# A change to a kernel

A Trainium2 kernel in Tile. Each change is traced through the code before it is run; then its result is given, and at the end why.

## The inputs

From the reference program:

~~~python
D_MODEL = 1024
BATCH = 1
SEQ = 512
DEPTH = 2
D_MIX = D_MODEL
D_S5 = D_MIX // 2
S5_GROUP = 16
S5_GROUPS = D_S5 // S5_GROUP
S5_STATE = 64
DT_MIN = 0.001
DT_MAX = 0.1
D_GLA = D_MIX - D_S5
GLA_HEADS = 4
GLA_DV = D_GLA // GLA_HEADS
GLA_DK = GLA_DV // 2
GLA_KDIM = GLA_HEADS * GLA_DK
GLA_GATE_RANK = 16
GLA_GATE_NORM = 16.0
GLA_CHUNK = 64
D_IN = D_S5 + 2 * GLA_KDIM + 2 * D_GLA + GLA_GATE_RANK
D_FF = 256 * (-(-(8 * D_MODEL) // (3 * 256)))
EPS = 1e-6
kernel_name = "hymba_s5_gla_hybrid_trunk"
_drawn_inputs = setup_inputs
def setup_inputs(seed: int = 0) -> dict:
    key = jax.random.key(seed)
    ks = jax.random.split(key, 22)
    n_idx = jnp.arange(S5_STATE, dtype=jnp.float32)
    lam_im = jnp.broadcast_to(jnp.pi * n_idx, (DEPTH, S5_GROUPS, S5_STATE))
    return {
        'x': _normal(ks[0], (BATCH, SEQ, D_MODEL), 1.0),
        'norm_mix': 1.0 + _normal(ks[1], (DEPTH, D_MODEL), 0.02),
        'w_in': _normal(ks[2], (DEPTH, D_MODEL, D_IN), D_MODEL ** -0.5),
        's5_lam_re': -0.5 + _normal(ks[3], (DEPTH, S5_GROUPS, S5_STATE), 0.01),
        's5_lam_im': lam_im + _normal(ks[4], (DEPTH, S5_GROUPS, S5_STATE), 0.01),
        's5_b_re': _normal(ks[5], (DEPTH, S5_GROUPS, S5_STATE, S5_GROUP), (2 * S5_GROUP) ** -0.5),
        's5_b_im': _normal(ks[6], (DEPTH, S5_GROUPS, S5_STATE, S5_GROUP), (2 * S5_GROUP) ** -0.5),
        's5_c_re': _normal(ks[7], (DEPTH, S5_GROUPS, S5_GROUP, S5_STATE), S5_STATE ** -0.5),
        's5_c_im': _normal(ks[8], (DEPTH, S5_GROUPS, S5_GROUP, S5_STATE), S5_STATE ** -0.5),
        's5_d': _normal(ks[9], (DEPTH, D_S5), 1.0),
        's5_log_step': jax.random.uniform(ks[10], (DEPTH, S5_GROUPS), jnp.float32,
                                          minval=math.log(DT_MIN), maxval=math.log(DT_MAX)),
        's5_w_glu': _normal(ks[11], (DEPTH, D_S5, D_S5), D_S5 ** -0.5),
        's5_b_glu': _normal(ks[12], (DEPTH, D_S5), 0.02),
        's5_out_norm': 1.0 + _normal(ks[13], (DEPTH, D_S5), 0.02),
        'gla_w_gate': _normal(ks[14], (DEPTH, GLA_GATE_RANK, GLA_KDIM), GLA_GATE_RANK ** -0.5),
        'gla_b_gate': _normal(ks[15], (DEPTH, GLA_KDIM), 0.1),
        'gla_out_norm': 1.0 + _normal(ks[16], (DEPTH, D_GLA), 0.02),
        'w_out': _normal(ks[17], (DEPTH, D_MIX, D_MODEL), D_MIX ** -0.5),
        'norm_ffn': 1.0 + _normal(ks[18], (DEPTH, D_MODEL), 0.02),
        'w_ffn_in': _normal(ks[19], (DEPTH, D_MODEL, 2 * D_FF), D_MODEL ** -0.5),
        'w_ffn_out': _normal(ks[20], (DEPTH, D_FF, D_MODEL), D_FF ** -0.5),
        'norm_final': 1.0 + _normal(ks[21], (D_MODEL,), 0.02),
    }
def setup_inputs(seed=0):
    import zlib
    import numpy as np
    out = dict(_drawn_inputs(seed))
    spreads = {}
    factors = {'s5_lam_re': 8.0,
     's5_b_glu': 7.353,
     's5_out_norm': 3.119,
     'gla_out_norm': 5.718,
     'norm_ffn': 3.112,
     'norm_final': 2.749}
    for name, (base, spread) in spreads.items():
        noise = np.random.default_rng([zlib.crc32(name.encode()), seed]).standard_normal(out[name].shape)
        drawn = base * np.exp(spread * noise) if base else spread * noise
        out[name] = __import__('jax').numpy.asarray(drawn.astype(out[name].dtype))
    for name, factor in factors.items():
        out[name] = (out[name] * factor).astype(out[name].dtype)
    return out
~~~

## The kernel

This version passes the check below. Parts that the changes do not touch are left out, as marked.

~~~python
import math
from contextlib import ExitStack
import numpy as np
import concourse.bass as bass
import concourse.tile as tile
from concourse import mybir
from concourse._compat import with_exitstack
F32 = mybir.dt.float32
F32R = mybir.dt.float32r
U32 = mybir.dt.uint32
AF = mybir.ActivationFunctionType
ALU = mybir.AluOpType
P = 128
L = 512
DM = 1024
KD = DM // P
DEPTH = 2
D_IN = 2064
DFF = 2816
NFF = DFF // P
EPS = 1e-6
NCH = 8
TS = 4
CS = 16
NB = 4
UB = 8
WARM = 9
AUXG = (1, 2)
NFULL = KD - 2
HL = L // 2
halfs = (slice(0, HL), slice(HL, L))
FIN_ORDER = (1, 0, 2, 3)
FIN_POOL = ((1, 0),)
FIN_SOLO = ((1, 1),)
FIN_ACT = ((1, 3),)
GLU_MID = 1
NORM_AT = 3
POOL_W = (17,)
FF_PARTS = (3, 4, 5, 5, 5)
O_Q, O_K, O_V, O_G, O_R = 512, 768, 1024, 1536, 2048
SMALL = {}
# ... lines 42 to 48 left out
NSMALL = _off
NHEAD = SMALL["wgate"][0]
NROT = 16 + P // 16
CONST = {}
# ... lines 53 to 56 left out
NCONST = _off
NCST = NCONST - NROT
def ff_plan():
    parts = []
    n0 = 0
    for n in FF_PARTS:
        parts.append(list(range(n0, n0 + n)))
        n0 += n
    return parts
def out_order(kk):
    order = []
    head = [(n, k) for n in range(2) for k in kk[:-1]] + [(n, kk[-1]) for n in range(2)]
    order += head
    for n in range(2, KD):
        order += [(n, k) for k in kk]
    return order
TAIL = [("glu", n) for n in range(4)] + [("s5", n) for n in range(KD)] + [("gla", n) for n in range(KD)]
def block_order():
# ... lines 75 to 84 left out
    for what, n in TAIL:
        if what == "glu":
            order += [("glu", k, n * P) for k in range(4)]
        else:
            order += [("out", 4 * (what == "gla") + k, n * P) for k in range(4)]
    parts = ff_plan()
    def ff_in(j):
        r = []
        for base in (0, DFF):
            r += [("fin", k, base + j * P) for k in range(KD)]
        return r
    for i, part in enumerate(parts):
        order += [b for j in (part if i == 0 else part[1:]) for b in ff_in(j)]
        if i + 1 < len(parts):
            order += ff_in(parts[i + 1][0])
        order += [("fout", k, n * P) for n, k in out_order(part)]
    return order
ORDER = block_order()
BIDX = {b: i for i, b in enumerate(ORDER)}
NUNIT = len(ORDER) // UB
assert NUNIT * UB == len(ORDER) == len(BIDX)
class Weights:
    LOOK = 2
    def __init__(self, tc, pool, src):
        self.tc, self.nc, self.pool, self.src = tc, tc.nc, pool, src
        self.raw, self.split = {}, {}
        self.next_raw = self.next_split = 0
    def load(self, upto):
        while self.next_raw <= min(upto, DEPTH * NUNIT - 1):
            u = self.next_raw
            t = self.pool.tile([P, UB * P], F32, tag="raw", name=f"raw{u}", bufs=2)
            self.raw[u] = t
            self.next_raw += 1
            self.nc.sync.dma_start(t, self.src[u])
    def head(self):
        raw = self.raw.pop(0)
        hi = self.pool.tile([P, UB * P], F32R, tag="whi", name="whi0", bufs=3)
        lo = self.pool.tile([P, UB * P], F32R, tag="wlo", name="wlo0", bufs=3)
        self.split[0] = (hi, lo)
        self.next_split = 1
        for a, b in ((0, 2), (2, 8)):
            s = slice(a * P, b * P)
            self.nc.scalar.copy(hi[:, s], raw[:, s])
            self.nc.vector.tensor_tensor(lo[:, s], raw[:, s], hi[:, s].bitcast(F32), op=ALU.subtract)
            yield
    def ensure(self, u):
        while self.next_split <= min(u + self.LOOK, DEPTH * NUNIT - 1):
            v = self.next_split
            self.load(v + 1)
            raw = self.raw.pop(v)
            hi = self.pool.tile([P, UB * P], F32R, tag="whi", name=f"whi{v}", bufs=3)
            lo = self.pool.tile([P, UB * P], F32R, tag="wlo", name=f"wlo{v}", bufs=3)
            self.nc.scalar.copy(hi, raw)
            with self.tc.high_priority():
                (self.nc.gpsimd if v in POOL_W else self.nc.vector).tensor_tensor(lo, raw, hi.bitcast(F32), op=ALU.subtract)
            self.split[v] = (hi, lo)
            self.next_split += 1
            self.split.pop(v - 6, None)
    def tick(self):
        if self.at % UB == UB - 1:
            self.ensure(self.at // UB + 1)
    def get(self, l, blk, width=1):
        b = BIDX[blk]
        u = l * NUNIT + b // UB
        s = (b % UB) * P
        self.ensure(u)
        self.at = l * NUNIT * UB + b + width - 1
        hi, lo = self.split[u]
        return hi[:, s:s + width * P], lo[:, s:s + width * P]
@with_exitstack
def tile_trunk(
    ctx: ExitStack,
    tc: tile.TileContext,
    xt: bass.AP,
    wst: bass.AP,
    wr: bass.AP,
    small: bass.AP,
    s5l: bass.AP,
    s5bc: bass.AP,
    const: bass.AP,
    out: bass.AP,
):
    nc = tc.nc
    PS = bass.MemoryType.PSUM
    cp = ctx.enter_context(tc.tile_pool(name="cp", bufs=1))
    wp = ctx.enter_context(tc.tile_pool(name="wp", bufs=1))
    ap = ctx.enter_context(tc.tile_pool(name="ap", bufs=1))
    pp = ctx.enter_context(tc.tile_pool(name="pp", bufs=1, space=PS))
    NACT = 47
    def act(name, dt=F32, shape=(P, L)):
        return ap.tile(list(shape), dt, tag="act", name=name, bufs=NACT)
    def psum(name, tag="mm"):
        return pp.tile([P, L], F32, tag=tag, name=name, bufs=4)
    W = Weights(tc, wp, wst)
    xall = cp.tile([P, NHEAD + KD * L], F32, name="xall")
    xT = [xall[:, NHEAD + k * L:NHEAD + (k + 1) * L] for k in range(KD)]
    cst = cp.tile([P, NCST], F32, name="cst")
    sml = [cp.tile([P, NSMALL], F32, name=f"sml{l}") for l in range(DEPTH)]
    lam = cp.tile([P, 3, DEPTH, 16], F32, name="lam")
    cidx_t = cp.tile([P, NROT], F32, name="cidx_t")
    ones = cp.tile([P, P], F32, name="ones")
    bias = cp.tile([P, 4], F32, name="bias")
    b_eps, b_one, b_hpi = bias[:, 0:1], bias[:, 1:2], bias[:, 2:3]
    loaded = [None]
    def table(name):
        if loaded[0] != name:
            nc.scalar.preload_act_table_set(name)
            loaded[0] = name
    GELU = "gelu_apprx_tanh_and_others"
    LNEXP, SILU = "natural_log_exp_and_others", "silu_and_others"
    def startup():
        table(LNEXP)
        raw0 = wp.tile([P, UB * P], F32, tag="raw", name="raw0", bufs=2)
        W.raw[0], W.next_raw = raw0, 1
        def load_x(k0, k1):
            a, b = (NHEAD + k0 * L if k0 else 0), NHEAD + k1 * L
            nc.sync.dma_start(xall[:, a:b], xt[:, a:b])
        def load_w(a, b):
            nc.sync.dma_start(raw0[:, a * P:b * P], wst[0][:, a * P:b * P])
        load_x(0, 1)
        load_w(0, 2)
        load_x(1, 2)
        load_w(2, 8)
        load_x(2, 4)
        W.load(1)
        load_x(4, 6)
        load_x(6, 8)
        nc.sync.dma_start(lam, s5l)
        wr_load(0)
        nc.sync.dma_start(cidx_t, const[:, CONST["cidx"][0]:CONST["cidx"][1]])
        nc.sync.dma_start(sml[0][:, NHEAD:], small[0][:, NHEAD:])
        nc.vector.memset(ones, 1.0)
        warm = psum("warm", "aux")
        for _ in range(WARM):
            nc.tensor.matmul(warm[:, 0:P], ones, ones, start=True, stop=True)
        nc.vector.memset(bias[:, 0:1], EPS)
        nc.vector.memset(bias[:, 1:2], 1.0)
        nc.vector.memset(bias[:, 2:3], math.pi / 2)
    def C(n):
        a, b = CONST[n]
        return cst[:, a:b]
    def S(l, n):
        a, b = SMALL[n]
        if l == 0 and b <= NHEAD:
            return xall[:, a:b]
        return sml[l][:, a:b]
    Wk = cp.tile([P, 16, 2, P], F32, name="Wk")
    Vx = cp.tile([P, 16, 2, TS, 2, 16], F32, name="Vx")
    Tz = cp.tile([P, 16, P], F32, name="Tz")
    cosT = cp.tile([P, 16, P], F32, name="cosT")
    sinT = cp.tile([P, 16, P], F32, name="sinT")
    M, A, SB = ALU.mult, ALU.add, ALU.subtract
    RND = 1.5 * 2.0 ** 23
    NS = DEPTH * 16
    sp = {}
    def prep_small():
        v = nc.vector
        def st(n):
            sp[n] = cp.tile([P, NS], F32, name=f"sp_{n}")
            return sp[n]
        tmp = act("sptmp")
        cnt = [0]
        def tm():
            i = cnt[0] % 16
            cnt[0] += 1
            return tmp[:, NS * i:NS * i + NS]
        def tt(o, a, b, op):
            v.tensor_tensor(o, a, b, op=op)
        lr, li, ls = (lam[:, i].rearrange("p a b -> p (a b)") for i in range(3))
        step, dl, th, mag = tm(), tm(), tm(), tm()
        mag4 = st("mag4")
        nc.scalar.activation(step, ls, AF.Exp)
        tt(dl, lr, step, M)
        tt(th, li, step, M)
        nc.scalar.activation(mag, dl, AF.Exp)
        nc.scalar.activation(mag4, dl, AF.Exp, scale=float(TS))
        kk, r0, ab, sn, cs = tm(), tm(), tm(), tm(), tm()
        v.tensor_scalar(kk, th, 1.0 / (2 * math.pi), RND, op0=M, op1=A)
        v.tensor_scalar(kk, kk, -RND, None, op0=A)
        c1 = 6.28125
        c2 = float(np.float32(np.round((2 * math.pi - c1) * 2.0 ** 22) / 2.0 ** 22))
        c3 = 2 * math.pi - c1 - c2
        v.scalar_tensor_tensor(r0, kk, -c1, th, op0=M, op1=A)
        v.scalar_tensor_tensor(r0, kk, -c2, r0, op0=M, op1=A)
        v.scalar_tensor_tensor(r0, kk, -c3, r0, op0=M, op1=A)
        PIF = 3.1415925
        v.tensor_scalar(r0, r0, PIF, -PIF, op0=ALU.min, op1=ALU.max)
        rho, rk, rhi, rlo = tm(), tm(), st("rhi"), st("rlo")
        v.tensor_scalar(rho, r0, TS / (2 * math.pi), None, op0=M)
        v.tensor_scalar(rk, rho, RND, -RND, op0=A, op1=A)
        tt(rho, rho, rk, SB)
        v.tensor_scalar(rhi, rho, 192.0, -192.0, op0=A, op1=A)
# ... lines 277 to 301 left out
        def cmul(n, x, y):
            r, i = st(f"a{n}r"), st(f"a{n}i")
            xr, xi, yr, yi = sp[f"a{x}r"], sp[f"a{x}i"], sp[f"a{y}r"], sp[f"a{y}i"]
            tt(r, xr, yr, M)
            tt(t1, xi, yi, M)
            tt(r, r, t1, SB)
            tt(i, xr, yi, M)
            tt(t1, xi, yr, M)
            tt(i, i, t1, A)
# ... lines 311 to 314 left out
    def bcast(a, shape, axis):
        return a.unsqueeze(axis).to_broadcast(list(shape))
    def spv(n, l):
        return sp[n][:, 16 * l:16 * l + 16]
    g3 = [P, 16, 16]
    def v3(t, i=0):
        return t[:, 256 * i:256 * i + 256].rearrange("p (a b) -> p a b", a=16)
    def v4(t):
        return t.rearrange("p (a b) -> p a b", a=4)
    def prep_load(l, blks=None):
        bcs = []
        for i in range(2):
            t = act(f"bc{l}{i}")
            nc.sync.dma_start(t, s5bc[l][:, 2 * i:2 * i + 2].rearrange("p a b -> p (a b)"))
            bcs.append(t)
        return bcs, *(blks or blocks(l))
    def blocks(l):
        return zeros(f"bk{l}"), zeros(f"ck{l}")
    def zeros(name):
        r = []
        for i in range(2):
            t = act(f"{name}{i}")
            nc.gpsimd.memset(t, 0.0)
            r.append(t)
        return r
    def blk4(t):
        return t.rearrange("p (a b c) -> p a b c", a=16, b=2)
    def cplx(e, l, xr, xi, yr, yi, dst_r, dst_i, conj=False):
        ta, tb = act(f"pt{l}"), act(f"pt{l}")
        u = [v3(ta, 0), v3(ta, 1), v3(tb, 0), v3(tb, 1)]
# ... lines 345 to 348 left out
        for o, a, b in dst_r(u[0], u[1]):
            e.tensor_tensor(o, a, b, op=A if conj else SB)
        for o, a, b in dst_i(u[2], u[3]):
            if conj:
                e.tensor_tensor(o, b, a, op=SB)
            else:
                e.tensor_tensor(o, a, b, op=A)
    def halves(t):
        def f(a, b):
            return [
                (t[64 * g:64 * g + 64, :, g, :], a[64 * g:64 * g + 64], b[64 * g:64 * g + 64])
                for g in range(2)
            ]
        return f
    def prep_w(l, e, pl):
# ... lines 364 to 373 left out
        def to_w(t, part, d):
            for q in range(4):
                nc.vector.transpose(
                    Wk[32 * d:32 * d + 32, :, part, 32 * q:32 * q + 32], t[32 * q:32 * q + 32]
                )
        def flat(t):
            return t.rearrange("p a b -> p (a b)")
# ... lines 381 to 385 left out
        for n in (2, 3, 1):
            w = ws[n]
            for t in w:
                nc.gpsimd.memset(t, 0.0)
            if n > 1:
                cplx(nc.gpsimd, l, bbr, bbi, spv(f"a{n}r", l), spv(f"a{n}i", l),
                     halves(blk4(w[0])), halves(blk4(w[1])))
        to_w(bk[0], 0, 3)
# ... lines 394 to 402 left out
    def prep_v(l, e, pl):
# ... lines 404 to 410 left out
        for n in (1, 2, 3, 4):
            cplx(e, l, cr, nci, spv(f"a{n}r", l), spv(f"a{n}i", l),
                 halves(Vx[:, :, 0, n - 1]), halves(Vx[:, :, 1, n - 1]), conj=True)
            yield
        idd = act(f"idd{l}")
# ... lines 416 to 423 left out
        ps = psum(f"kt{l}", "aux")
        for j in range(4):
            c = slice(j * P, j * P + 32), slice(j * P + 32, (j + 1) * P)
            for part in range(2):
                for b in range(NB):
                    pr = 4 * b + j
                    q = slice(32 * pr, 32 * pr + 32)
                    nc.tensor.matmul(
                        ps[32 * b:32 * b + 32, c[0]], bk[part][:, q], ck[part][:, q],
                        start=(part == 0), stop=(part == 1),
                    )
            for part in range(2):
                for b in range(NB):
                    pr = 4 * b + j
                    nc.tensor.matmul(
                        ps[32 * b:32 * b + 32, c[1]], bk[part][:, 32 * pr:32 * pr + 32],
                        Vx[:, pr, part, 0:3].rearrange("p a b c -> p (a b c)"),
# ... lines 441 to 457 left out
        def v16(t):
            return t[:, 0:16 * NROT].rearrange("p (a b) -> p a b", a=16)
        cidx = bcast(cidx_t, sh, 1)
        f, k, g = act(f"rf{l}"), act(f"rk{l}"), act(f"rg{l}")
        v = nc.vector
        n = 16 * NROT
        v.tensor_tensor(v16(f), cidx, bcast(sp["rhi"][:, sl], sh, 2), op=M)
        v.tensor_scalar(k[:, 0:n], f[:, 0:n], RND, -RND, op0=A, op1=A)
        v.tensor_tensor(f[:, 0:n], f[:, 0:n], k[:, 0:n], op=SB)
        v.tensor_tensor(v16(g), cidx, bcast(sp["rlo"][:, sl], sh, 2), op=M)
        v.tensor_tensor(f[:, 0:n], f[:, 0:n], g[:, 0:n], op=A)
        v.tensor_scalar(k[:, 0:n], f[:, 0:n], RND, -RND, op0=A, op1=A)
        v.tensor_tensor(f[:, 0:n], f[:, 0:n], k[:, 0:n], op=SB)
        yield
        table(SILU)
        nc.scalar.activation(k[:, 0:n], f[:, 0:n], AF.Abs)
        nc.scalar.activation(g[:, 0:n], f[:, 0:n], AF.Sin, scale=6.283185)
        nc.scalar.activation(k[:, 0:n], k[:, 0:n], AF.Sin, scale=-6.283185, bias=b_hpi)
        yield
        for b in range(NB):
            so = slice(4 * b, 4 * b + 4)
            full = [P, 4, P // 16, 16]
            def fine(t):
                return v16(t)[:, so, 0:16].unsqueeze(2).to_broadcast(full)
            def coarse(t):
                return v16(t)[:, so, 16:NROT].unsqueeze(3).to_broadcast(full)
            def tv(t):
                return t.rearrange("p a (x y) -> p a x y", y=16)
            t = act(f"rt{l}{b}")
            tw = t.rearrange("p (a x y) -> p a x y", a=4, y=16)
            co, si = tv(cosT[:, so]), tv(sinT[:, so])
            e.tensor_tensor(co, coarse(k), fine(k), op=M)
            e.tensor_tensor(tw, coarse(g), fine(g), op=M)
            e.tensor_tensor(co, co, tw, op=SB)
            e.tensor_tensor(si, coarse(g), fine(k), op=M)
            e.tensor_tensor(tw, coarse(k), fine(g), op=M)
            e.tensor_tensor(si, si, tw, op=A)
            yield
    def mm3(ps, whi, wlo, xh, xl, start, stop):
        nc.tensor.matmul(ps, whi, xh, start=start, stop=False)
        nc.tensor.matmul(ps, whi, xl, start=False, stop=False)
        nc.tensor.matmul(ps, wlo, xh, start=False, stop=stop)
    def split(name, src, gain=None, eng=nc.vector):
        hi, lo = act(name + "h", F32R), act(name + "l", F32R)
        if gain is None:
            nc.scalar.copy(hi, src)
            eng.tensor_tensor(lo, src, hi.bitcast(F32), op=ALU.subtract)
        else:
            nc.scalar.activation(hi, src, AF.Copy, scale=gain)
            nc.vector.scalar_tensor_tensor(
                lo, src, gain, hi.bitcast(F32), op0=ALU.mult, op1=ALU.subtract
            )
        return hi, lo
    class SumSq:
        def __init__(self, name):
            self.acc, self.name, self.eng = None, name, nc.gpsimd
        def add(self, src, scale=1.0):
            t = act(f"sq_{self.name}")
            nc.scalar.activation(t, src, AF.Square, scale=scale)
            if self.acc is None:
                self.acc = t
            else:
                self.eng.tensor_tensor(self.acc, self.acc, t, op=ALU.add)
    def rstd_of(sq, n, name, sq2=None):
        ps = psum(f"ss_{name}", "aux")
        nc.tensor.matmul(ps, ones, sq, start=True, stop=sq2 is None)
        if sq2 is not None:
            nc.tensor.matmul(ps, ones, sq2, start=False, stop=True)
        r = act(f"rs_{name}")
        table(LNEXP)
        nc.scalar.activation(r, ps, AF.Ln, scale=1.0 / n, bias=b_eps)
        nc.scalar.activation(r, r, AF.Exp, scale=-0.5)
        return r
    class XPrep:
        def __init__(self, l, which):
            self.h, self.l, self.gain = {}, {}, S(l, which)
            self.ss = SumSq(f"x{l}{which}")
        def split(self, k):
            self.h[k], self.l[k] = split(f"x{k}", xT[k], self.gain[:, k:k + 1])
        def add(self, k):
            self.split(k)
            self.ss.add(xT[k])
    wrs, wraw = {}, {}
    def wr_load(l):
        wraw[l] = act(f"wrr{l}", F32, (P, KD, 16))
        nc.sync.dma_start(wraw[l], wr[l])
    def r_weights(l):
        raw = wraw.pop(l)
        t = wrs[l] = cp.tile([P, KD, 32], F32, tag="wrs", name=f"wrs{l}")
        nc.gpsimd.memset(t[:, :, 16:32], 0.0)
        nc.vector.tensor_tensor(t[:, :, 0:16], raw, bcast(S(l, "nmix"), [P, KD, 16], 2), op=M)
    def ntc(t):
        return t.rearrange("p (n t c) -> p n t c", n=NCH, t=TS)
    def nct(t):
        return t.rearrange("p (n c t) -> p n t c", n=NCH, t=TS)
    def mix(l, xp, nxt, bg):
        def dense(blkf, name, tag="mm", at=None):
            ps = psum(name, tag)
            for k in range(KD):
                hi, lo = W.get(l, blkf(k))
                mm3(ps, hi, lo, xp.h[k], xp.l[k], k == 0, k == KD - 1)
                if at and k in at:
                    at[k]()
            W.tick()
            flush()
            return ps
        late = []
        region = ExitStack()
        def flush():
            while late:
                late.pop(0)()
        wr_s = wrs[l]
        R = {}
        def norm():
            rstd = R["rstd"] = rstd_of(xp.ss.acc, DM, f"mix{l}")
            pt = psum(f"rc{l}", "aux")
            for m in range(4):
                nc.tensor.matmul(
                    pt[:, m:m + 1], xp.ss.acc[:, m * P:(m + 1) * P], ones[:, 0:1],
                    start=True, stop=True,
                )
            rcol = R["rcol"] = cp.tile([P, 4], F32, tag="rcol", name=f"rcol{l}")
            table(LNEXP)
            nc.scalar.activation(rcol, pt[:, 0:4], AF.Ln, scale=1.0 / DM, bias=b_eps)
            nc.scalar.activation(rcol, rcol, AF.Exp, scale=-1.0)
        def unit_rows():
            rU = R["rU"] = act(f"rU{l}", F32, (P, P))
            rv = ntc(R["rstd"])
            for t in range(TS):
                h = slice(32 * t, 32 * t + 32)
                nc.vector.tensor_copy(rU[h].rearrange("p (n c) -> p n c", n=NCH), rv[h, :, t, :])
        U = {}
        def pair(b0, b1, name):
            ps = [psum(f"{name}{i}") for i in range(2)]
            for i, k in [(i, k) for k in range(KD) for i in range(2)]:
                hi, lo = W.get(l, (b0, b1)[i](k))
                mm3(ps[i], hi, lo, xp.h[k], xp.l[k], k == 0, k == KD - 1)
            return ps
        def u_pair():
            ps = pair(lambda k: ("in", k, 0), lambda k: ("in", k, P), f"u{l}")
            r_tile()
            def stats():
                norm()
                with tc.high_priority():
                    nc.vector.tensor_tensor(R["r"], R["psr"], R["rstd"], op=M)
                unit_rows()
                if l == 0:
                    bg()
                u_evac(0, ps[0])
                W.LOOK = 2
            if l == 0:
                W.LOOK = 1
            ps2 = dense(lambda k: ("in", k, 2 * P), f"u{l}2", at={NORM_AT: stats})
            gate_a(0)
            gate_a(1)
            u_copy(1, ps[1])
            gate_c(0)
            gate_c(1)
            u_scale(1)
            u_evac(2, ps2)
        def u_tile(b, mid=None):
            ps = dense(lambda k: ("in", k, b * P), f"u{l}{b}")
            if mid is not None:
                mid()
            u_copy(b, ps)
            if l == 0:
                bg()
            u_scale(b)
        def u_evac(b, ps):
            u_copy(b, ps)
            u_scale(b)
        def u_scale(b):
            nc.vector.tensor_tensor(U[b], U[b], bcast(R["rU"], [P, 4, P], 1), op=M)
        def u_copy(b, ps):
            u = act(f"U{l}{b}", F32, (P, 4, P))
            pv = ntc(ps)
            for j in range(4):
                for t in range(TS):
                    nc.scalar.copy(
                        u[32 * t:32 * t + 32, j].rearrange("p (n c) -> p n c", n=NCH),
                        pv[32 * j:32 * j + 32, :, t, :],
                    )
            U[b] = u
        def r_tile():
            psr = R["psr"] = psum(f"r{l}")
            for k0 in (0, 4):
                for j in range(4):
                    k = k0 + j
                    nc.tensor.matmul(
                        psr[32 * j:32 * j + 32], wr_s[:, k], xT[k], start=(k0 == 0), stop=(k0 == 4),
                    )
            R["r"] = act(f"rsb{l}")
        E, dec, qd, ki, ke = {}, {}, {}, {}, {}
        cums = {}
        def gate_a(hp):
            ps = psum(f"gt{l}{hp}", "aux")
            a = SMALL["wgate"][0] + hp * P
            nc.tensor.matmul(ps, sml[l][:, a:a + P], R["r"], start=True, stop=True)
            bg_ = S(l, "bgate")[:, hp:hp + 1]
            ab, mn = act(f"ab{l}{hp}"), act(f"mn{l}{hp}")
# ... lines 658 to 664 left out
        def gate_c(hp):
            ab, mn = cums[hp]
            cum = ab
            with tc.high_priority():
                nc.vector.tensor_tensor(mn, mn, ab, op=SB)
                nc.vector.tensor_tensor_scan(cum, C("reset"), mn, 0.0, M, A)
                cv = cum.rearrange("p (n s) -> p n s", n=NCH)
                nc.vector.tensor_tensor(
                    mn.rearrange("p (n s) -> p n s", n=NCH), cv[:, :, 63:64].to_broadcast([P, NCH, 64]), cv,
                    op=SB,
                )
        def gate_b(hp):
            cum, mn = cums.pop(hp)
            e, ei, ee = act(f"E{l}{hp}"), act(f"Ei{l}{hp}"), act(f"Ee{l}{hp}")
            table(LNEXP)
            nc.scalar.activation(ntc(e), nct(cum), AF.Exp, scale=1.0 / 16)
            nc.scalar.activation(ntc(ei), nct(cum), AF.Exp, scale=-1.0 / 16)
            nc.scalar.activation(ntc(ee), nct(mn), AF.Exp, scale=1.0 / 16)
            d = dec[hp] = cp.tile([P, NCH], F32, tag=f"dec{hp}", name=f"dec{l}{hp}")
            nc.vector.tensor_copy(d, e.rearrange("p (n s) -> p n s", n=NCH)[:, :, 63])
            E[hp] = (e, ei, ee)
        def q_tile(hp, mid=None):
            ps = dense(lambda k: ("in", k, O_Q + hp * P), f"q{l}{hp}")
            if mid is not None:
                mid()
            e = E[hp][0]
            nc.vector.scalar_tensor_tensor(e, ps, 0.125, e, op0=M, op1=M)
            qz = [act(f"qz{l}{hp}{i}", F32, (P, 4, 2, 64)) for i in range(2)]
            for i in range(2):
                hf = slice(i * L // 2, (i + 1) * L // 2)
                for d in range(2):
                    r = slice(64 * d, 64 * d + 64)
                    nc.gpsimd.memset(qz[i][r, :, 1 - d], 0.0)
                    nc.vector.tensor_tensor(
                        qz[i][r, :, d], e[r, hf].rearrange("p (n t) -> p n t", n=4),
# ... lines 700 to 702 left out
        def k_tile(hp):
            ps = dense(lambda k: ("in", k, O_K + hp * P), f"k{l}{hp}")
            _, ei, ee = E[hp]
            nc.vector.tensor_tensor(ei, ps, ei, op=M)
            nc.vector.tensor_tensor(ee, ps, ee, op=M)
            ki[hp], ke[hp] = ei, ee
        rot = {}
        def s5_fwd(b):
            ps = [psum(f"x{l}{b}{i}", "aux") for i in range(2)]
            for part in range(2):
                for j in range(4):
                    nc.tensor.matmul(
                        ps[part][:, j * P:(j + 1) * P], Wk[:, 4 * b + j, part], U[b][:, j],
                        start=True, stop=True,
                    )
            co = cosT[:, 4 * b:4 * b + 4].rearrange("p a b -> p (a b)")
# ... lines 719 to 724 left out
            v.tensor_tensor(a3, ps[1], co, op=M)
            pe = nc.gpsimd
            pe.tensor_tensor(a1, a1, a2, op=A)
            pe.tensor_tensor(a3, a3, a4, op=SB)
# ... lines 729 to 737 left out
        def s5_back(b):
# ... lines 739 to 741 left out
            sr, sm = act(f"sr{l}{b}"), act(f"sm{l}{b}")
            nc.gpsimd.memset(v4(sr)[:, :, 0:1], 0.0)
            nc.gpsimd.memset(v4(sm)[:, :, 0:1], 0.0)
            v.tensor_tensor(a1, a2, co, op=M)
            v.tensor_tensor(a3, a4, si, op=M)
            pe = nc.gpsimd
            pe.tensor_tensor(
                v4(sr)[:, :, 1:P], v4(a1)[:, :, 0:P - 1], v4(a3)[:, :, 0:P - 1], op=SB
# ... lines 750 to 755 left out
            sst5[b] = (sr, sm)
        y, yh = {}, {}
        def s5_y(b):
            sr, sm = sst5.pop(b)
            ps = psum(f"y{l}{b}", "aux")
            for j in range(4):
                o = ps[:, j * P:(j + 1) * P]
                pr = 4 * b + j
                cs = slice(j * P, (j + 1) * P)
                nc.tensor.matmul(o, Tz[:, pr], U[b][:, j], start=True, stop=False)
                for part, s_ in ((0, sr), (1, sm)):
                    nc.tensor.matmul(
                        o, Vx[:, pr, part].rearrange("p a b c -> p (a b c)"), s_[:, cs],
                        start=False, stop=(part == 1),
                    )
            t_ = y[b] = act(f"y{l}{b}")
# ... lines 772 to 781 left out
        def v_tiles(mid):
            flush()
            vps = [psum(f"v{l}{m}") for m in range(4)]
            for k in range(KD):
                hi, lo = W.get(l, ("in", k, O_V), 4)
                for m in range(4):
                    ms = slice(m * P, (m + 1) * P)
                    nc.tensor.matmul(vps[m], xp.h[k][:, ms], hi, start=(k == 0), stop=False)
                    nc.tensor.matmul(vps[m], xp.h[k][:, ms], lo, start=False, stop=False)
                    nc.tensor.matmul(vps[m], xp.l[k][:, ms], hi, start=False, stop=(k == KD - 1))
                if k < KD - 1:
                    W.tick()
                for f in mid.get(k, ()):
                    f()
            for m in range(4):
                t = act(f"v{l}{m}")
                if m % 2:
                    nc.vector.tensor_scalar(t, vps[m], R["rcol"][:, m:m + 1], None, op0=M)
                else:
                    nc.scalar.mul(t, vps[m], R["rcol"][:, m:m + 1])
                v_sb.append(t)
            W.tick()
        keT, Sst, upds = [], [], {}
        def ke_t(hp):
            ps = psum(f"kT{l}{hp}", "aux")
            for m in range(4):
                ms = slice(m * P, (m + 1) * P)
                nc.tensor.transpose(ps[:, ms], ke[hp][:, ms], C("ident"))
            t = act(f"keT{l}{hp}")
            nc.scalar.copy(t, ps)
            keT.append(t)
        def upd_a(hp):
            sst = [act(f"sst{l}{hp}{i}", F32, (P, 4, P)) for i in range(2)]
            Sst.append(sst)
            ups = [psum(f"up{l}{hp}{par}") for par in range(2)]
            for n in range(NCH - 1):
                tk = slice(64 * (n % 2), 64 * (n % 2) + 64)
                for e in range(2):
                    nc.tensor.matmul(
                        ups[n % 2][64 * e:64 * e + 64, (n // 2) * P:(n // 2 + 1) * P],
                        keT[hp][tk, (n // 2) * P + 64 * e:(n // 2) * P + 64 * e + 64],
                        v_sb[n // 2][tk, (2 * hp + e) * P:(2 * hp + e + 1) * P],
                        start=True, stop=True,
                    )
            upds[hp] = ups
        def upd_b(hp):
            ups, sst = upds.pop(hp), Sst[hp]
            for n in range(NCH - 1):
                up = ups[n % 2][:, (n // 2) * P:(n // 2 + 1) * P]
                nxt_s = sst[(n + 1) // 4][:, (n + 1) % 4]
                if n == 0:
                    nc.vector.tensor_copy(nxt_s, up)
                else:
                    nc.vector.scalar_tensor_tensor(
                        nxt_s, sst[n // 4][:, n % 4], dec[hp][:, n:n + 1], up, op0=M, op1=A,
                    )
        scT = {}
        def score(h):
            hp, dk = h // 2, slice(64 * (h % 2), 64 * (h % 2) + 64)
            t = act(f"sc{l}{h}")
            nc.gpsimd.memset(t, 0.0)
            ps = psum(f"sc{l}{h}", "aux")
            for m in range(4):
                ms = slice(m * P, (m + 1) * P)
                q = qd[hp][m // 2][dk, 2 * (m % 2):2 * (m % 2) + 2, h % 2]
                nc.tensor.matmul(ps[:, ms], ki[hp][dk, ms], q, start=True, stop=True)
            nc.vector.copy_predicated(v4(t), bcast(C("causal"), [P, 4, P], 1).bitcast(U32), v4(ps))
            scT[h] = t
        sg = {}
        def g_tile(h):
            ps = dense(lambda k: ("in", k, O_G + h * P), f"g{l}{h}", "aux" if h in AUXG else "mm")
            g = act(f"g{l}{h}")
            nc.vector.tensor_tensor(g, ps, R["rstd"], op=M)
            sg[h] = g
            if l == 0 and h < 3:
                table(SILU)
                nc.scalar.activation(g, g, AF.Silu)
                return
            t = act(f"th{l}{h}")
            if loaded[0] != SILU:
                table(GELU)
            nc.scalar.activation(t, g, AF.Tanh, scale=0.5)
            late.append(lambda: nc.vector.scalar_tensor_tensor(g, t, 1.0, g, op0=A, op1=M))
        o_sb = {}
        def o_half(hp, i):
            pm = psum(f"o{l}{hp}{i}", "aux")
            ps = pm.rearrange("p (n e t) -> p n e t", n=4, e=2)
            for j in range(2):
                m = 2 * i + j
                for e in range(2):
                    h = 2 * hp + e
                    nc.tensor.matmul(
                        ps[:, 2 * j:2 * j + 2, e], v_sb[m][:, h * P:(h + 1) * P],
                        scT[h][:, m * P:(m + 1) * P], start=j == 0 and e == 0, stop=False,
                    )
                for n in (2 * m, 2 * m + 1):
                    if n == 0:
                        continue
                    nc.tensor.matmul(
                        pm[:, (n % 4) * P:(n % 4 + 1) * P], Sst[hp][n // 4][:, n % 4],
                        qd[hp][i][:, n % 4].rearrange("p e t -> p (e t)"),
                        start=False, stop=n % 4 == 3,
                    )
            for e in range(2):
                h = 2 * hp + e
                if i == 0:
                    o_sb[h] = (act(f"o{l}{h}"), act(f"os{l}{h}"))
                o, sq = (t[:, 256 * i:256 * i + 256].rearrange("p (n t) -> p n t", n=4) for t in o_sb[h])
                nc.scalar.copy(o, ps[:, :, e])
                nc.scalar.activation(sq, ps[:, :, e], AF.Square)
        hbias = cp.tile([P, 4], F32, tag="hb", name=f"hb{l}")
        hg = cp.tile([P, 8], F32, tag="hg", name=f"hg{l}")
        nc.vector.tensor_scalar(hbias, S(l, "bglu"), 0.5, None, op0=M)
        nc.vector.tensor_scalar(hg[:, 0:4], S(l, "s5n"), 0.5, None, op0=M)
        nsilu = 3 if l == 0 else 0
        if nsilu:
            nc.vector.tensor_copy(hg[:, 4:4 + nsilu], S(l, "glan")[:, 0:nsilu])
        nc.vector.tensor_scalar(hg[:, 4 + nsilu:8], S(l, "glan")[:, nsilu:], 0.5, None, op0=M)
        ss = SumSq(f"s5{l}")
        go, s5o = {}, {}
        def glu(n, *mid):
            ps = psum(f"gl{l}{n}")
            for k in range(4):
                hi, lo = W.get(l, ("glu", k, n * P))
                mm3(ps, hi, lo, yh[k][0], yh[k][1], k == 0, k == 3)
                if k == GLU_MID:
                    for f in mid:
                        f()
            t = act(f"gt{l}{n}")
            table(GELU)
            nc.scalar.activation(t, ps, AF.Tanh, scale=0.5, bias=hbias[:, n:n + 1])
            nc.vector.scalar_tensor_tensor(t, t, 1.0, y[n], op0=A, op1=M)
            s5o[n] = split(f"so{l}{n}", t, hg[:, n:n + 1])
            ss.add(t, 0.5)
        def gla_out(h):
            r = rstd_of(o_sb[h][1], P, f"gla{l}{h}")
            o = o_sb[h][0]
            nc.vector.tensor_tensor(o, o, r, op=M)
            nc.vector.scalar_tensor_tensor(o, o, hg[:, 4 + h:5 + h], sg[h], op0=M, op1=M)
            go[h] = split(f"go{l}{h}", o)
        def s5_norm():
            R["s5"] = rstd_of(ss.acc, 512, f"s5{l}")
        held = []
        def w_gla(n):
            ps = psum(f"wo{l}g{n}")
            for k in range(4):
                hi, lo = W.get(l, ("out", 4 + k, n * P))
                mm3(ps, hi, lo, go[k][0], go[k][1], k == 0, k == 3)
            nc.vector.tensor_tensor(xT[n], xT[n], ps, op=A)
            nxt.add(n)
        def s5_evac(n, ps):
            t = act(f"wo{l}{n}")
            nc.vector.tensor_tensor(t, ps, R["s5"], op=M)
            nc.gpsimd.tensor_tensor(xT[n], xT[n], t, op=A)
        def w_s5(n):
            ps = psum(f"wo{l}s{n}")
            for k in range(4):
                hi, lo = W.get(l, ("out", k, n * P))
                mm3(ps, hi, lo, s5o[k][0], s5o[k][1], k == 0, k == 3)
            held.append((n, ps))
            if n == 1:
                s5_norm()
            if n >= 1:
                while held:
                    s5_evac(*held.pop(0))
        def y_split(b):
            yh[b] = split(f"yg{l}{b}", y[b], eng=nc.gpsimd if l == 0 and b < 3 else nc.vector)
        if l > 0:
            u_pair()
            u_tile(3, lambda: (gate_b(0), gate_b(1)))
            s5_fwd(0)
            q_tile(0)
            s5_back(0)
            s5_fwd(1)
            k_tile(0)
            q_tile(1)
            s5_y(0)
            s5_back(1)
            s5_fwd(2)
            k_tile(1)
            s5_y(1)
            s5_back(2)
            s5_fwd(3)
            g_tile(0)
            ke_t(0)
            ke_t(1)
            s5_back(3)
            g_tile(1)
            s5_y(2)
            g_tile(2)
            y_split(0)
            y_split(1)
            y_split(2)
            v_tiles({k: [lambda h=k // 2 - 1: score(h)] for k in (2, 4, 6)})
            score(3)
            s5_y(3)
            y_split(3)
            g_tile(3)
        else:
            region.enter_context(tc.manual_schedule(engines={mybir.EngineType.DVE}))
            u_pair()
            bg()
            bg()
            u_tile(3, lambda: (gate_b(0), gate_b(1)))
            q_tile(0)
            bg()
            k_tile(0)
            bg()
            q_tile(1)
            bg()
            k_tile(1)
            bg()
            g_tile(0)
            bg()
            g_tile(1)
            ke_t(0)
            bg()
            g_tile(2)
            ke_t(1)
            bg()
            region.close()
            v_tiles({
                0: [bg, bg],
                1: [bg],
                2: [lambda: s5_fwd(0), bg],
                3: [lambda: s5_back(0)],
                4: [lambda: score(0), lambda: s5_fwd(1)],
# ... lines 1009 to 1030 left out
        after = {
            ("glu", 1): lambda: upd_b(1),
            ("glu", 3): lambda: o_half(1, 1),
        }
        after.update({("s5", n): lambda n=n: gla_out(n) for n in range(4)})
        for key in TAIL:
            what, n = key
            if what == "glu":
                glu(n, *([hooks[key]] if key in hooks else []))
            else:
                (w_gla if what == "gla" else w_s5)(n)
            if key in after:
                after[key]()
    def ffn(l, xp, nxt, bg):
# ... lines 1045 to 1047 left out
        def ff_in(j):
            pg, pu = psum(f"fg{l}{j}"), psum(f"fu{l}{j}")
            first = rstd[0] is None
            ks = [range(KD - 1), (KD - 1,)] if first else [range(KD)]
            for kk in ks:
                for base, ps in ((0, pg), (DFF, pu)):
# ... lines 1054 to 1056 left out
            if first:
                rstd[0] = rstd_of(xp.ss.acc, DM, f"ffn{l}")
            g, u = act(f"fg{l}{j}"), act(f"fu{l}{j}")
            nc.vector.tensor_tensor(g, pg, rstd[0], op=M)
# ... lines 1061 to 1063 left out
            nc.vector.tensor_tensor(u, g, u, op=M)
            hs[j] = split(f"h{l}{j}", u)
            bg()
        def ff_out(part, last):
            ps = {}
            if last and l + 1 == DEPTH:
                table(LNEXP)
            for n, k in out_order(part):
                if last and l + 1 == DEPTH and n >= NFULL:
                    continue
                if n not in ps:
                    ps[n] = psum(f"fo{l}{n}")
                hi, lo = W.get(l, ("fout", k, n * P))
                mm3(ps[n], hi, lo, hs[k][0], hs[k][1], k == part[0], k == part[-1])
                if k == part[-1]:
                    nc.vector.tensor_tensor(xT[n], xT[n], ps[n], op=A)
                    if last:
                        nxt.add(n)
            if last and l + 1 == DEPTH:
                with tc.manual_schedule(engines={mybir.EngineType.DVE}):
                    ff_end(part)
        def ff_end(part):
            blk = {(n, k): W.get(l, ("fout", k, n * P)) for n in range(NFULL, KD) for k in part}
            def tile_half(n, h, at=None, *pre):
                ps = psum(f"fo{l}{n}{h}")
                c = halfs[h]
                for k in part:
                    if k == at:
                        for f in pre:
                            f()
                    hi, lo = blk[n, k]
                    mm3(ps[:, 0:HL], hi, lo, hs[k][0][:, c], hs[k][1][:, c], k == part[0], k == part[-1])
                nc.vector.tensor_tensor(xT[n][:, c], xT[n][:, c], ps[:, 0:HL], op=A)
                nxt.add_half(n, h)
# ... lines 1098 to 1107 left out
        for i, part in enumerate(parts):
            for j in (part if i == 0 else part[1:]):
                ff_in(j)
            if i + 1 < len(parts):
                ff_in(parts[i + 1][0])
            ff_out(part, i + 1 == len(parts))
    class Final:
        def __init__(self):
            self.ss = SumSq("fin")
            self.gain = S(0, "nfin")
            self.sq, self.r, self.ps = {}, {}, {}
        def add(self, k):
            self.ss.add(xT[k])
            nc.scalar.mul(xT[k], xT[k], self.gain[:, k:k + 1])
        def add_half(self, k, h):
            t = self.sq[k, h] = act(f"sqh{k}{h}")[:, 0:HL]
            nc.scalar.activation(t, xT[k][:, halfs[h]], AF.Square)
            if k < KD - 1:
                nc.gpsimd.tensor_tensor(t, t, self.ss.acc[:, halfs[h]], op=A)
        def stat(self, h, k):
            first, last = k == NFULL, k == KD - 1
            if first:
                self.ps[h] = psum(f"ss_fin{h}", "aux")[:, 0:HL]
            nc.tensor.matmul(self.ps[h], ones, self.sq[k, h], start=first, stop=last)
            if last:
                r = self.r[h] = act(f"rs_fin{h}")[:, 0:HL]
                nc.scalar.activation(r, self.ps[h], AF.Ln, scale=1.0 / DM, bias=b_eps)
                nc.scalar.activation(r, r, AF.Exp, scale=-0.5)
        def scale(self, h, order):
            for i in order:
                o = act(f"fin{h}{i}", F32, (P, 2, HL))
                for k in (2 * i, 2 * i + 1):
                    x, y = xT[k][:, halfs[h]], o[:, k % 2]
                    if k >= NFULL:
                        nc.vector.scalar_tensor_tensor(y, x, self.gain[:, k:k + 1], self.r[h], op0=M, op1=M)
                    else:
                        (nc.gpsimd if (h, i) in FIN_POOL else nc.vector).tensor_tensor(y, x, self.r[h], op=M)
                    if (h, i) in FIN_SOLO:
                        nc.sync.dma_start(out[h][:, k], y)
                if (h, i) in FIN_SOLO:
                    continue
                (nc.scalar if (h, i) in FIN_ACT else nc.sync).dma_start(out[h][:, 2 * i:2 * i + 2], o)
    def chain(*gens):
        for g in gens:
            yield from g
    def drain(g):
        for _ in g:
            pass
    with tc.manual_schedule(engines={mybir.EngineType.PE, mybir.EngineType.Activation, mybir.EngineType.SP}):
        startup()
        xp = XPrep(0, "nmix")
        small_ = prep_small()
        rots = prep_rot(0, nc.gpsimd)
        nc.gpsimd.memset(Vx, 0.0)
        nc.gpsimd.memset(Tz, 0.0)
        blks = blocks(0)
        head = W.head()
        next(head)
        for k in range(KD):
            xp.split(k)
            if k == 1:
                next(head)
# ... lines 1170 to 1172 left out
            if k > 2:
                xp.ss.add(xT[k - 3])
        W.LOOK = 2
        next(small_)
        r_weights(0)
        W.ensure(0)
        for k in range(KD - 3, KD):
            xp.ss.add(xT[k])
        pl = prep_load(0, blks)
        nc.sync.dma_start(cst, const[:, 0:NCST])
# ... lines 1183 to 1185 left out
        pw_ = prep_w(0, nc.vector, pl)
        pv_ = prep_v(0, nc.gpsimd, pl)
        next(pv_)
        step0 = [0]
        BG_W = (1, 0, 1, 1, 1, 1, 1, 1, 1, 1, 1)
        def bg0():
# ... lines 1192 to 1198 left out
            i -= 1
            for _ in range(BG_W[i] if i < len(BG_W) else 0):
                next(pw_, None)
            if i == 4:
# ... lines 1203 to 1209 left out
        for l in range(DEPTH):
            xf = XPrep(l, "nffn")
            mix(l, xp, xf, bg0)
            if l + 1 < DEPTH:
                xp = XPrep(l + 1, "nmix")
                side = {}
                def bg1():
                    if not side:
                        wr_load(l + 1)
                        side["pl"], side["n"] = prep_load(l + 1), 0
                        return
                    if "g" not in side:
                        r_weights(l + 1)
                        side["g"] = chain(
                            prep_w(l + 1, nc.gpsimd, side["pl"]),
                            prep_v(l + 1, nc.gpsimd, side["pl"]),
                            prep_rot(l + 1, nc.gpsimd),
                        )
                    side["n"] += 1
                    for _ in range(1 if side["n"] < 8 else 2):
                        next(side["g"], None)
                with tc.manual_schedule(engines={mybir.EngineType.DVE}):
                    ffn(l, xf, xp, bg1)
                drain(side["g"])
            else:
                fin = Final()
                ffn(l, xf, fin, lambda: None)
def tokens():
    n, t, c = np.meshgrid(np.arange(NCH), np.arange(TS), np.arange(CS), indexing="ij")
    return (64 * n + TS * c + t).ravel()
def lay_out(a):
# ... lines 1241 to 1252 left out
    def put(l, n, v):
        a0, b0 = SMALL[n]
        small[l, :v.shape[0], a0:b0] = v
    def gp(v):
        return v.reshape(16, 2, 64).transpose(1, 2, 0).reshape(P, 16)
    s5l = np.empty((P, 3, DEPTH, 16), np.float32)
    s5bc = np.empty((DEPTH, P, 4, 16, 16), np.float32)
    for l in range(DEPTH):
# ... lines 1261 to 1267 left out
        put(l, "dskip", np.tile(f["s5_d"][l].reshape(16, 32).T, (TS, 1)))
# ... lines 1269 to 1278 left out
    def putc(n, v):
        const[:, CONST[n][0]:CONST[n][1]] = v
# ... lines 1281 to 1287 left out
_INS = ["xt", "wst", "wr", "small", "s5l", "s5bc", "const"]
def kernel(**inputs):
    import concourse.bacc as bacc
    from concourse.bass_utils import run_bass_kernel_spmd
    arr = lay_out(inputs)
    nc = bacc.Bacc("TRN2", target_bir_lowering=False, num_devices=1)
    arrays, args = {}, []
    for name in _INS:
        arrays[f"in_{name}_dram"] = arr[name]
        args.append(nc.dram_tensor(f"in_{name}_dram", arr[name].shape, F32, kind="ExternalInput").ap())
    args.append(nc.dram_tensor("out_0_dram", (2, P, KD, HL), F32, kind="ExternalOutput").ap())
    with tile.TileContext(nc, schedule_with_timeline_sim=True) as tc:
        tile_trunk(tc, *args)
    r = run_bass_kernel_spmd(nc, [arrays], core_ids=[0])
# ... lines 1302 to 1306 left out
~~~

## The check

Each version is built for the chip and then run in the instruction-level simulator with its race detector on. The run must end, and the outputs must be finite and agree with the reference within bounds. A version can fail by a data race, a semaphore race, a deadlock, NaN or inf, wrong values, a read of memory that it has not written, or a refusal by the build. The simulator fills memory that was never written with NaN and refuses most reads of bytes that still belong to an earlier tile. Tile gives a tile its slot at its first write; tiles of one tag take their slots in the order in which the code first writes them, while other ready work may be reordered; a deadlock over slots is found when the kernel is built.

## Change 1, to the kernel above

~~~diff
--- before.py
+++ after.py
@@ -182,7 +182,8 @@
     sml = [cp.tile([P, NSMALL], F32, name=f"sml{l}") for l in range(DEPTH)]
     lam = cp.tile([P, 3, DEPTH, 16], F32, name="lam")
     cidx_t = cp.tile([P, NROT], F32, name="cidx_t")
-    ones = cp.tile([P, P], F32, name="ones")
+    ones_r = cp.tile([P, P], F32R, name="ones")
+    ones = ones_r.bitcast(F32)
     bias = cp.tile([P, 4], F32, name="bias")
     b_eps, b_one, b_hpi = bias[:, 0:1], bias[:, 1:2], bias[:, 2:3]
     loaded = [None]
@@ -213,7 +214,7 @@
         wr_load(0)
         nc.sync.dma_start(cidx_t, const[:, CONST["cidx"][0]:CONST["cidx"][1]])
         nc.sync.dma_start(sml[0][:, NHEAD:], small[0][:, NHEAD:])
-        nc.vector.memset(ones, 1.0)
+        nc.vector.memset(ones_r, 1.0)
         warm = psum("warm", "aux")
         for _ in range(WARM):
             nc.tensor.matmul(warm[:, 0:P], ones, ones, start=True, stop=True)
@@ -518,11 +519,13 @@
                 self.acc = t
             else:
                 self.eng.tensor_tensor(self.acc, self.acc, t, op=ALU.add)
-    def rstd_of(sq, n, name, sq2=None):
+    def rstd_of(sq, n, name):
         ps = psum(f"ss_{name}", "aux")
-        nc.tensor.matmul(ps, ones, sq, start=True, stop=sq2 is None)
-        if sq2 is not None:
-            nc.tensor.matmul(ps, ones, sq2, start=False, stop=True)
+        if isinstance(sq, tuple):
+            nc.tensor.matmul(ps, ones_r, sq[0], start=True, stop=False)
+            nc.tensor.matmul(ps, ones_r, sq[1], start=False, stop=True)
+        else:
+            nc.tensor.matmul(ps, ones, sq, start=True, stop=True)
         r = act(f"rs_{name}")
         table(LNEXP)
         nc.scalar.activation(r, ps, AF.Ln, scale=1.0 / n, bias=b_eps)
@@ -920,7 +923,7 @@
             nc.vector.scalar_tensor_tensor(o, o, hg[:, 4 + h:5 + h], sg[h], op0=M, op1=M)
             go[h] = split(f"go{l}{h}", o)
         def s5_norm():
-            R["s5"] = rstd_of(ss.acc, 512, f"s5{l}")
+            R["s5"] = rstd_of(R["s5q"], 512, f"s5{l}")
         held = []
         def w_gla(n):
             ps = psum(f"wo{l}g{n}")
@@ -939,13 +942,15 @@
                 hi, lo = W.get(l, ("out", k, n * P))
                 mm3(ps, hi, lo, s5o[k][0], s5o[k][1], k == 0, k == 3)
             held.append((n, ps))
+            if n == 0:
+                R["s5q"] = split(f"sqs{l}", ss.acc, eng=nc.gpsimd)
             if n == 1:
                 s5_norm()
             if n >= 1:
                 while held:
                     s5_evac(*held.pop(0))
         def y_split(b):
-            yh[b] = split(f"yg{l}{b}", y[b], eng=nc.gpsimd if l == 0 and b < 3 else nc.vector)
+            yh[b] = split(f"yg{l}{b}", y[b])
         if l > 0:
             u_pair()
             u_tile(3, lambda: (gate_b(0), gate_b(1)))
~~~

### Trace

1. The diff in order.
 - Hunk 1: the `cp` tile "ones", [P, P], becomes F32R under the name `ones_r`; `ones` becomes its F32 view.
 - Hunk 2: the startup memset writes `ones_r`.
 - Hunk 3: `rstd_of` drops `sq2`; a tuple argument now gives two matmuls with `ones_r` into one "aux" PSUM tile.
 - Hunk 4: `s5_norm` passes `R["s5q"]` instead of `ss.acc`.
 - Hunk 5: `w_s5(0)` splits `ss.acc` into two new tiles of tag "act", the subtraction on GpSimd.
 - Hunk 5 also: `y_split` always subtracts on VectorE.

2. Size and view of `ones`. F32 and F32R are both 4 bytes, so the tile keeps 128 x 4 = 512 bytes per partition and the SBUF sum is unchanged. `bitcast` directly on a whole tile is already used in `hi.bitcast(F32)`, where `hi` is a `pool.tile` result. The view is then sliced, `ones[:, 0:1]` in `norm`; the kernel slices before its bitcast in `hi[:, s].bitcast(F32)`. Either order names an access pattern of the same element size, so column 0 is still column 0.

3. Is the view taken before any write a problem? `ones = ones_r.bitcast(F32)` only builds an access pattern; the slot is given at the first write, `nc.vector.memset(ones_r, 1.0)` in `startup()`. Everything reading `ones` comes later in the code: nine warm matmuls, `rstd_of`, `norm`, `Final.stat`. Both names lead to one tile, so the memset is the recorded producer for reads through either. No bytes are read unwritten, and the pool has no second tile with that name.

4. Is the memset legal on F32R? The target is SBUF, VectorE, 4 bytes per element, 4-byte aligned. The kernel already writes F32R tiles from VectorE (`tensor_tensor(lo, ...)`), ScalarE and GpSimd, but never by memset. The value 1.0 has an empty mantissa, so any rounding to F32R leaves it exact. The Trainium skill does not say that a memset of this dtype is refused. No printed line decides it against the change; a residual doubt about the builder remains.

5. Operand types in `rstd_of`. Tuple branch: stationary `ones_r` is F32R [128, 128], moving `sq[0]` and `sq[1]` are F32R [128, 512], output F32 [128, 512] = 2048 bytes, one bank. This is the pairing that `mm3` already issues with `whi` and `xh`. Had `ones` (F32) been paired with F32R the types would be mixed, but the branch uses `ones_r`. Else branch: F32 view with F32 `sq`, as before. Flags: the first matmul has start=True, the second start=False and stop=True, so the second adds into bits that the first set, which agrees with the Trainium skill's PSUM page on accumulation groups.

6. Which callers exist? Printed: `norm` with `xp.ss.acc`, `ff_in` with `xp.ss.acc`, `gla_out` with `o_sb[h][1]`, `s5_norm`. None passes `sq2`. The first three pass a tile, not a tuple, and reach the else branch. Parts of `ffn` and `ff_in` are left out, but the `rstd_of` call there is printed whole.

7. Is `R["s5q"]` set before it is read? TAIL runs glu 0..3, then s5 0..7. `w_s5(0)` holds its PSUM tile, then sets `R["s5q"]`. `w_s5(1)` calls `s5_norm()`, which reads it. Each `mix` call makes its own `R`, so layer 1 does not see layer 0's pair. Inside `mix`, `split` is the outer function; `XPrep.split` is a method and does not shadow it.

8. Is `ss.acc` complete at the split? `glu(n)` ends with `ss.add(t, 0.5)`: trip 0 sets `acc` to its Square tile, trips 1, 2 and 3 add on GpSimd in place. All four precede `w_s5(0)` in code order. The ScalarE copy into `hi` reads `acc` after the third add, a tracked dependency across engines; the GpSimd subtraction reads `acc` and `hi` after both. Nothing writes `acc` afterwards. GpSimd touches only SBUF here, and subtraction into an F32R tile on GpSimd is what the old `y_split` did in layer 0.

9. Value. `hi` is `acc` rounded, `lo` is `acc - hi` rounded to F32R, and both are summed against exact ones in fp32. The lost part is the rounding of the small remainder, the same error level that `mm3` accepts for its operands; there it even drops the lo-by-lo term, which is absent here because the ones have no low part. The scale 1/512 and EPS are unchanged. Without `lo` the rounding would show more; both halves are multiplied, so the result stays finite and close.

10. Do two more "act" tiles exhaust 47 slots? At `w_s5(0)` the tiles with later uses in the code are: `s5o` 8, `o_sb` 8, `sg` 4, `acc` 1, together 21. `v_sb`, `scT`, `Sst` and `qd` have their last use in `o_half(1, 1)`, placed after glu 3 and so earlier; `yh` and `y` end with glu 3. Adding two gives 23. Even with those just-finished tiles still occupying slots, their releases wait only on earlier code, not on the new tiles. Next, `wo{l}0` and `rs_s5` follow, then `gla_out` adds `go`, while `nxt.add` in `w_gla` builds up 16 split tiles. By then the pair was released by the two matmuls in `s5_norm` at n = 1. The peak at `w_gla` is therefore not raised.

11. Can the new wait close a cycle? TensorE in code order: `w_s5(0)`, `w_s5(1)`, then the two norm matmuls. They wait on ScalarE's copy and on GpSimd's subtraction. ScalarE's copy stands after the fourth Square and waits on GpSimd's third add, which waits only on Squares. GpSimd work that needs the norm, the `xT` add in `s5_evac`, is downstream of it and not upstream. The "mm" tag holds n = 0 and n = 1, two of four buffers; the aux tile is one as before. No edge points back.

12. `y_split` on VectorE. For layer 0, b < 3, the subtraction moves from GpSimd to VectorE. Operands `y[b]` and `hi` are full 128-partition SBUF tiles, both starting in quadrant 0, so the hang condition on differing quadrants is not met. The default `eng=nc.vector` is bound at definition, after `nc = tc.nc`. Layer 0's calls sit in lines left out; the printed `region.close()` precedes the v tiles, and layer 1 already uses VectorE. Tile orders the reads of `y` and writes of `lo` on whichever engine.

13. Weighing: no certain fault is met on the printed lines. The riskiest new access is the F32R matmul pair reading `R["s5q"]`, closed by the split at `n == 0` preceding `s5_norm` at `n == 1`; second is the F32R memset, which only the builder could refuse. The forecast is that the version passes.

Verdict before the run: it passes the check (chance of passing: 80 in 100).

### Result

The version was refused by the build.

~~~text
AssertionError: memset: ap has dtype dt.float32r, which MEMSET cannot write (the compiler back end fails NEFF generation with NCC_IXCG864, an ISA check); memset a float32 bitcast of the access pattern instead, ap.bitcast(dt.float32), which fills it with the constant's float32 bits (a float32r matmul truncates the low 12 mantissa bits of whatever the tile holds)
  line 1305, in kernel: tile_trunk(tc, *args)
  line 1162, in tile_trunk: startup()
  line 217, in startup: nc.vector.memset(ones_r, 1.0)
~~~

## Trying a fix

The message says that MEMSET cannot write an access pattern of dtype float32r, and it names `nc.vector.memset(ones_r, 1.0)`, line 217 in `startup`. Hunk 1 made the tile F32R and hunk 2 pointed the memset at it; hunk 2 sets the refusal off. Step 4 weighed this very write and let it pass as a doubt. The other F32R tiles come from copies, activations and tensor operations, and the other printed memsets write F32 tiles, so the slip stands once. A repair can fill the same bytes through a float32 pattern. `ones`, the F32 bitcast of `ones_r`, already exists before `startup()` runs. Memsetting it keeps the F32R tile for the new matmul pair. The low 12 mantissa bits of 1.0 are zero, so the truncation that the message describes loses nothing.

~~~diff
--- before.py
+++ after.py
@@ -215,5 +215,5 @@
         nc.sync.dma_start(cidx_t, const[:, CONST["cidx"][0]:CONST["cidx"][1]])
         nc.sync.dma_start(sml[0][:, NHEAD:], small[0][:, NHEAD:])
-        nc.vector.memset(ones_r, 1.0)
+        nc.vector.memset(ones, 1.0)
         warm = psum("warm", "aux")
         for _ in range(WARM):
~~~

The memset now writes float32 over all 512 bytes per partition of the one tile, and both views read it afterwards. No tile or wait is added. A remaining risk is that the build wants an F32R matmul operand to be written as F32R, though the message itself offers this form. The refusal came in `startup`, so it also hid the later hunks: two more "act" tiles and the subtractions moved to VectorE. These look sound, so passing is likely. Chance of passing: 88 in 100.

The patched version passed the check.

The run confirms that filling the tile through its float32 view builds and passes; the patched version was not run on a chip. It cures the fault for the check and gives up no part of the change. No run tested the later hunks singly. "the other printed memsets write F32 tiles" goes too far: in `prep_w` the targets of `nc.gpsimd.memset(t, 0.0)` are chosen on left-out lines, so the printed lines do not show their dtype. The build of the patched version still bears out that the slip stands once, since it met no other memset of float32r.

## Why change 1 failed

The deciding rule comes from the build's message: the output access pattern of a MEMSET may not have dtype float32r, and the same bytes may be filled through a float32 bitcast. The view that serves already exists in `ones = ones_r.bitcast(F32)`. In the kernel before the change the memset passed because `ones` was itself an F32 tile.

On a chip. The build refuses this version, so no program exists and nothing reaches a chip.

The trace in hindsight. Step 4 went wrong. It asked "Is the memset legal on F32R?" and noted that F32R tiles are written "from VectorE (`tensor_tensor(lo, ...)`), ScalarE and GpSimd, but never by memset". It then let the missing rule count for the change: "No printed line decides it against the change". What was assumed is that an engine able to write F32R with one instruction can do so with another. The message's rule is on the instruction, MEMSET.

Apart from the changed one, the memsets whose tiles are printed target F32 tiles, and on the printed lines F32R tiles are filled only by copies, activations and subtractions. That showed an untried combination on a line of `startup()`, though not the refusal itself.

Step 13 named this memset second and still forecast a pass. The slot count of 21 plus 2 in step 10 agrees with the printed tiles, and the patched version passed with those two tiles in place. Step 10 does get an order wrong: by `after`, `gla_out(0)` runs right after `w_s5(0)`, so its tiles come before `rs_s5` and while the new pair is still held. Step 11 likewise leaves the matmul of `gla_out(0)` out of TensorE's order between `w_s5(0)` and `w_s5(1)`. Neither slip bears on the refusal.

To carry over. When a tile's dtype changes to float32r, check each instruction that writes it, not only the engine: MEMSET cannot write float32r, and the message's remedy is to memset a float32 bitcast of the same tile instead.
